# A change to a kernel

A Trainium2 kernel in Tile for eight cores. Each change is traced through the code before it is run; then its result is given, and at the end why.

## The inputs

From the reference program:

~~~python
D_MODEL = 2048
BATCH = 1
SEQ = 256
DEPTH = 2
N_A_LAYERS = (DEPTH + 1) // 2
N_B_LAYERS = DEPTH - N_A_LAYERS
RET_HEADS = 8
RET_DK = D_MODEL // RET_HEADS
RET_DV = 2 * RET_DK
RET_VDIM = RET_HEADS * RET_DV
RET_CHUNK = 128
ROPE_BASE = 10000.0
GN_EPS = 1e-5
ATT_HEADS = 16
ATT_DH = D_MODEL // ATT_HEADS
MOBA_BLOCK = 256
MOBA_TOPK = 3
MOBA_QCHUNK = 16
REL_BUCKETS = 32
REL_MAX_DIST = 1024
D_FF = 4 * D_MODEL
PLE_DIM = 256
RMS_EPS = 1e-6
NEG_INF = -1e30
kernel_name = "yoco_retention_moba_hybrid"
_drawn_inputs = setup_float32
def setup_float32(seed: int = 0) -> dict:
    key = jax.random.key(0)
    ks = jax.random.split(key, 20)
    f32 = jnp.float32
    def normal(k, shape, fan_in):
        return jax.random.normal(k, shape, f32) * (fan_in ** -0.5)
    def gain(k, shape):
        return 1.0 + 0.02 * jax.random.normal(k, shape, f32)
    ret_cols = 2 * D_MODEL + 2 * RET_VDIM
    return {
        "x": jax.random.normal(ks[0], (BATCH, SEQ, D_MODEL), f32),
        "p": jax.random.normal(ks[1], (DEPTH, BATCH, SEQ, PLE_DIM), f32),
        "ret_norm_g": gain(ks[2], (N_A_LAYERS, D_MODEL)),
        "ret_w_in": normal(ks[3], (N_A_LAYERS, D_MODEL, ret_cols), D_MODEL),
        "ret_w_out": normal(ks[4], (N_A_LAYERS, RET_VDIM, D_MODEL), RET_VDIM),
        "kv_norm_g": gain(ks[5], (D_MODEL,)),
        "w_kv": normal(ks[6], (D_MODEL, 2 * D_MODEL), D_MODEL),
        "att_norm_g": gain(ks[7], (N_B_LAYERS, D_MODEL)),
        "att_w_q": normal(ks[8], (N_B_LAYERS, D_MODEL, D_MODEL), D_MODEL),
        "att_w_o": normal(ks[9], (N_B_LAYERS, D_MODEL, D_MODEL), D_MODEL),
        "rel_bias": 0.5 * jax.random.normal(ks[10], (REL_BUCKETS, ATT_HEADS), f32),
        "mlp_norm_g": gain(ks[11], (DEPTH, D_MODEL)),
        "mlp_w_up": normal(ks[12], (DEPTH, D_MODEL, D_FF), D_MODEL),
        "mlp_w_down": normal(ks[13], (DEPTH, D_FF, D_MODEL), D_FF),
        "ple_norm_g": gain(ks[14], (DEPTH, D_MODEL)),
        "ple_w_up": normal(ks[15], (DEPTH, PLE_DIM, D_MODEL), PLE_DIM),
        "ple_w_gate": normal(ks[16], (DEPTH, D_MODEL, D_MODEL), D_MODEL),
        "final_norm_g": gain(ks[17], (D_MODEL,)),
    }
def setup_float32(seed=0):
    import zlib
    import numpy as np
    out = dict(_drawn_inputs(seed))
    spreads = {}
    factors = {'kv_norm_g': 8.0,
     'att_norm_g': 8.0,
     'mlp_norm_g': 2.77,
     'ple_norm_g': 42.32,
     'final_norm_g': 8.08}
    for name, (base, spread) in spreads.items():
        noise = np.random.default_rng([zlib.crc32(name.encode()), seed]).standard_normal(out[name].shape)
        drawn = base * np.exp(spread * noise) if base else spread * noise
        out[name] = __import__('jax').numpy.asarray(drawn.astype(out[name].dtype))
    for name, factor in factors.items():
        out[name] = (out[name] * factor).astype(out[name].dtype)
    return out
def setup_inputs():
    return {k: jnp.asarray(v).astype(jnp.bfloat16) for k, v in setup_float32(0).items()}
~~~

## The kernel

This version passes the check below. Parts that the changes do not touch are left out, as marked.

~~~python
import heapq
import math
import numpy as np
import ml_dtypes
import concourse.bass as bass
from concourse import mybir
A8 = ("core_a", "core_b", "hbm")
BF = mybir.dt.bfloat16
F32 = mybir.dt.float32
FH = mybir.dt.float16
U32 = mybir.dt.uint32
I32 = mybir.dt.int32
ACT = mybir.ActivationFunctionType
OP = mybir.AluOpType
AX = mybir.AxisListType
G = [list(range(8))]
ET = mybir.EngineType
def input_shard_spec():
    return {
        "ret_w_out": (None, A8, None),
        "att_w_q": (None, None, A8),
        "att_w_o": (None, None, A8),
# ... lines 23 to 31 left out
    half = 128
# ... lines 33 to 55 left out
def kernel(tc, ins, outs):
    nc = tc.nc
    out = outs[0]
    V, S, T, PL, SY = nc.vector, nc.scalar, nc.tensor, nc.gpsimd, nc.sync
# ... lines 60 to 64 left out
    wscr = nc.dram_tensor("t5_scratch", [2, 384], BF)
    pid = SY.partition_id()
    clk = [0.0]
# ... lines 68 to 77 left out
    ):
        def mm_tile(name):
            return pp.tile([128, 512], F32, name=name, tag="mm")
        def sm_tile(shape, dt, name):
            return pq.tile(shape, dt, name=name, tag="sm")
        ts, tt, stt = V.tensor_scalar, V.tensor_tensor, V.scalar_tensor_tensor
        def defer(ns, fn):
            seq[0] += 1
            heapq.heappush(pend, (clk[0] + ns, seq[0], fn))
        def run_due():
            while pend and pend[0][0] <= clk[0]:
                heapq.heappop(pend)[2]()
        def pm(out_, lhsT, rhs, **kw):
            T.matmul(out_, lhsT, rhs, **kw)
            clk[0] += 0.514 * int(np.prod(rhs.shape[1:]))
        def ptr(out_, in_, eye_):
            T.transpose(out_, in_, eye_)
            clk[0] += 66
        def mm(out_, lhsT, rhs, **kw):
            run_due()
            pm(out_, lhsT, rhs, **kw)
        def idle_to(t):
            n = int((t - clk[0]) * 0.75 / 131)
            if n >= 3:
                ps = mm_tile("idle")
                for _ in range(n):
                    T.matmul(ps[:, 0:256], warm[:, 0:128], warm[:], start=True, stop=True)
            clk[0] = max(clk[0], t)
        def until(flag):
            while not flag():
                due, _, fn = heapq.heappop(pend)
                idle_to(due)
                fn()
# ... lines 111 to 113 left out
        def need(ev):
            until(lambda: ev.ready is not None)
            while pend and pend[0][0] <= ev.ready:
                due, _, fn = heapq.heappop(pend)
                idle_to(due)
                fn()
            idle_to(ev.ready)
            return ev.tile
# ... lines 122 to 124 left out
        def wdma(out_, in_):
# ... lines 126 to 133 left out
            if gate_dep:
                tc.add_manual_dep(
# ... lines 136 to 140 left out
            if dep is not None:
                tc.add_manual_dep(
# ... lines 143 to 148 left out
        warm = cp.tile([128, 256], BF, name="warm")
        V.memset(warm[:], 0.0)
        eye = cp.tile([128, 128], BF, name="eye")
        SY.dma_start(out=eye[:], in_=eye_d[:, :])
        graw = cp.tile([64, 128], BF, name="graw")
        xt = ap_.tile([128, 2, 2048], BF, name="xt", tag="xt")
        x3 = ins["x"][0].rearrange("(h p) d -> p h d", p=128)
        win = ins["ret_w_in"][0].rearrange("(k p) n -> p k n", p=128)
        wqk = wp.tile([128, 16, 512], BF, name="wqk", tag="W0")
        wv = wp.tile([128, 16, 512], BF, name="wv", tag="W1")
        wg = wp.tile([128, 16, 512], BF, name="wg", tag="W2")
# ... lines 160 to 162 left out
        trig = cp.tile([128, 512], FH, name="trig")
        dec = cp.tile([128, 256], FH, name="dec")
# ... lines 165 to 180 left out
        xs = ap_.tile([128, 2, 256], BF, name="xs")
        SY.dma_start(out=xs[:], in_=x3[:, :, bass.ds(pid * 256, 256)])
        b16 = cp.tile([128, 514], BF, name="b16")
        J, oneh, one1 = b16[:, 0:128], b16[0:32, 128:512], b16[:, 512:513]
        rel = cp.tile([32, 2], BF, name="rel")
        pin = ap_.tile([128, 4, 256], BF, name="pin")
        pup = cp.tile([128, 4, 256], BF, name="pup")
        gfin = cp.tile([128, 256], BF, name="gfin")
        def load_small():
            SY.dma_start(out=b16[:], in_=b16_d[:, :])
            SY.dma_start(out=rel[:], in_=ins["rel_bias"][:, :])
            SY.dma_start(out=graw[16:32, :], in_=ins["kv_norm_g"].rearrange("(k p) -> k p", p=128))
            SY.dma_start(out=graw[32:48, :], in_=ins["att_norm_g"][0].rearrange("(k p) -> k p", p=128))
            SY.dma_start(out=graw[48:52, :], in_=ins["mlp_norm_g"].rearrange("l (k p) -> (l k) p", p=128))
            SY.dma_start(out=graw[52:56, :], in_=ins["ple_norm_g"].rearrange("l (k p) -> (l k) p", p=128))
        def load(dst, src, nk, cols, kstep=2, cstep=256):
            for c0 in range(0, cols, cstep):
                for k0 in range(0, nk, kstep):
                    wdma(dst[:, k0 : k0 + kstep, c0 : c0 + cstep], src[:, k0 : k0 + kstep, c0 : c0 + cstep])
        def kpn(a):
            return a.rearrange("(k p) n -> p k n", p=128)
        ups, dns, gates = [], [], []
        def load_up(layer, tags):
            src = kpn(ins["mlp_w_up"][layer])
            for i in range(2):
                t = wp.tile([128, 16, 512], BF, name=f"up{layer}{i}", tag=tags[i])
                load(t, src[:, :, 512 * i : 512 * i + 512], 16, 512)
                ups.append(t)
        def load_dn0(tags):
            src = ins["mlp_w_down"][0].rearrange("(r k p) n -> p (r k) n", p=128, k=8)
            for i in range(2):
                t = wp.tile([128, 8, 1024], BF, name=f"dn0{i}", tag=tags[i])
                for c in range(0, 1024, 256):
                    for k in (0, 4):
                        wdma(t[:, k : k + 4, c : c + 256], src[:, bass.ds(pid * 8 + k, 4), 1024 * i + c : 1024 * i + c + 256])
                dns.append(t)
        def load_dn1(tags):
            src = ins["mlp_w_down"][1].rearrange("(r g m p) n -> g p r m n", r=8, g=2, p=128)
            for g in range(2):
                t = wp.tile([128, 32, 256], BF, name=f"dn1{g}", tag=tags[g])
                for r in range(8):
                    wdma(t[:, 4 * r : 4 * r + 4, :], src[g, :, r, :, bass.ds(pid * 256, 256)])
                dns.append(t)
        def load_gate(layer):
            t = wp.tile([128, 16, 256], BF, name=f"gate{layer}", tag=["G0", "W2"][layer])
            load(t, kpn(ins["ple_w_gate"][layer]), 16, 256)
            gates.append(t)
        wo = wp.tile([128, 4, 2048], BF, name="wo", tag="W3")
        load_small()
        load(wo, kpn(ins["ret_w_out"][0]), 4, 2048)
        def load_p(l):
            sl = slice(2 * l, 2 * l + 2)
            SY.dma_start(out=pin[:, sl, :], in_=ins["p"][l, 0].rearrange("(h p) d -> p h d", p=128))
            SY.dma_start(out=pup[:, sl, :], in_=ins["ple_w_up"][l].rearrange("(k p) n -> p k n", p=128))
        load_p(0)
        load_up(0, ["U0", "U1"])
        def rsqrt(x, nm, between=()):
            between = list(between)
            def other():
                if between:
                    between.pop(0)()
            n = x.shape[1]
            y = kp.tile([128, n], F32, name="ry" + nm, tag=f"ry{n}", bufs=8)
            a = kp.tile([128, n], F32, name="ra" + nm, tag=f"ra{n}", bufs=4)
            cols = [slice(i, i + 1) for i in range(n)]
            ts(y[:].bitcast(I32), x.bitcast(I32), -0.5, float(0x5F3759DF), OP.mult, OP.add)
            other()
            for c in (3.0, 12.0):
                for i in cols:
                    stt(a[:, i], y[:, i], x[:, i], y[:, i], OP.mult, OP.mult)
                other()
                for i in cols:
                    stt(y[:, i], a[:, i], c, y[:, i], OP.subtract, OP.mult)
                if c == 3.0:
                    other()
            while between:
                other()
            return y
        def mean_sq(ev, nm, scale, eps):
            ms = kp.tile([128, 1], F32, name="ms" + nm, tag="ms", bufs=4)
            ev, c = (ev[1], 64) if isinstance(ev, tuple) else (ev, 128)
            n = ev.shape[2] - c
            mj = kp.tile([128, 8, n], F32, name="mj" + nm, tag=f"mj{n}", bufs=4)
            ts(mj[:], ev[:, :, c : c + n], scale, eps, OP.mult, OP.add, accum_out=ms[:])
            return ms
        def scaled_rsqrt(ev, nm, half):
            return rsqrt(mean_sq(ev, nm, cA[:, half : half + 1], cB[:, half : half + 1])[:], nm)
        block = []
        def close_block():
            if block:
                block.pop()[0].__exit__(None, None, None)
        def open_block(dests):
            close_block()
            cm = tc.collective(replica_groups=G, shared_outs=[d for _, d in dests], sems=len(dests), stream=f"s{len(opened) % 2}")
            opened.append(1)
            cc = cm.__enter__()
            block.append((cm, cc, {n: (sem, d) for sem, (n, d) in zip(cc.sems, dests)}))
        opened = []
        def exchange(ev, name, src, lat, **pattern):
            _, cc, dests = block[0]
            recv, dst = dests.pop(name)
            inc = cc.remote_dma_broadcast_einops(dst, src, remote_sem=recv, **(pattern or dict(repeat="R p f -> S p R f")))
            cc.wait_inc(recv, inc, acquire=[dst], **(dict(acquire_for_writing=[src]) if pattern else {}))
            ev.trigger = cc.last_trigger
            ev.tile = dst
            ev.ready = clk[0] + lat
        def ev_dest(name, half, n=129):
            return name, kp.tile([128, 8, n], F32, name=name, tag=f"ev{half}", bufs=2)[:]
        def ev_split(name, half):
            t = kp.tile([128, 8, 129], F32, name=name, tag=f"ev{half}", bufs=2)[:].rearrange("p r f -> p (r f)")
            return [(name + "ab"[i], t[:, a:b].rearrange("p (r f) -> p r f", r=8)) for i, (a, b) in enumerate(((0, 512), (512, 1032)))]
        def big(name, tag, shape=(2, 8, 256), dt=FH):
            return ap_.tile([128, *shape], dt, name=name, tag=tag)
        class Send:
            def __init__(self, h, half, nm, dt, gcol, tscale, split=False):
                self.split = split
                self.h, self.half, self.nm, self.dt, self.gcol, self.tscale = h, half, nm, dt, gcol, tscale
                self.pay = kp.tile([128, 129], F32, name="pay" + nm, tag=f"pay{half}")
                self.first = Ev()
                self.sq = kp.tile([128, 2, 128], BF, name="sq" + nm, tag="sq", bufs=3)
            def part(self, m):
                o = self.pay[:].bitcast(self.dt)[:, m * 128 : m * 128 + 128]
                S.activation(self.sq[:, m, :], self.h[:, m, :], ACT.Square)
                if self.gcol is None:
                    tt(o, self.h[:, m, :], self.tscale, OP.mult)
                else:
                    stt(o, self.h[:, m, :], gT[:, self.gcol + m : self.gcol + m + 1], self.tscale, OP.mult, OP.mult)
                if self.split and m == 0:
                    exchange(self.first, "ev" + self.nm + "a", self.pay[:, 0:64], 3300)
            def go(self, delay, after=None):
                ev = Ev()
                def fin():
                    ss = sm_tile([128, 1], F32, "ss" + self.nm)
                    for m in range(2):
                        pm(ss[:], self.sq[:, m, :], one1, start=(m == 0), stop=(m == 1))
                    S.copy(self.pay[:, 128:129], ss[:])
                    if self.split:
                        exchange(ev, "ev" + self.nm + "b", self.pay[:, 64:129], 2200)
                        ev.tile = (self.first.tile, ev.tile)
                    else:
                        exchange(ev, "ev" + self.nm, self.pay[:], 3300)
                    if after is not None:
                        after()
                defer(delay, fin)
                return ev
        def bcast(s, nm, keep=False):
            dt = F32 if keep else FH
            dg = kp.tile([128, 128], dt, name="dg" + nm, tag="dgf" if keep else "dg", bufs=2)
            ts(dg[:], eyef if keep else eyeh[:], s, None, OP.mult)
            sb = cp.tile([128, 128], F32, name="sb" + nm) if keep else kp.tile([128, 128], F32, name="sb" + nm, tag="sb", bufs=6)
            def fin():
                pb = sm_tile([128, 128], F32, "pb" + nm)
                pm(pb[:], ones[:] if keep else onesh[:], dg[:], start=True, stop=True)
                S.copy(sb[:], pb[:])
            return sb, fin
        def rhs_of(ev, k):
            if isinstance(ev, tuple):
                return ev[k % 2].bitcast(FH)[:, k // 2, 0:128]
            return ev.bitcast(FH)[:, k // 2, (k % 2) * 128 : (k % 2) * 128 + 128]
# ... lines 340 to 342 left out
        gT = cp.tile([128, 64], F32, name="gT")
# ... lines 344 to 346 left out
        eyef32 = cp.tile([128, 128], F32, name="eyef32")
        V.tensor_copy(eyef32[:], eye[:])
        eyef = eyef32[:]
        ones = cp.tile([128, 128], F32, name="ones")
        V.memset(ones[:], 1.0)
        eyeh = cp.tile([128, 128], FH, name="eyeh")
        V.tensor_copy(eyeh[:], eye[:])
        onesh = cp.tile([128, 128], FH, name="onesh")
        V.memset(onesh[:], 1.0)
        xT = ap_.tile([128, 16, 256], BF, name="xT", tag="xT")
        ssq4 = cp.tile([128, 2, 4], F32, name="ssq4")
        junk = ap_.tile([128, 2, 2048], BF, name="junk", tag="ub0")
        def x_transposes(c):
            tp = [sm_tile([128, 2, 256], BF, f"tp{c}{e}") for e in range(2)]
            for j in range(4):
                for h in range(2):
                    k = 4 * c + j
                    ptr(tp[j % 2][:, j // 2, h * 128 : h * 128 + 128], xt[:, h, k * 128 : k * 128 + 128], eye[:])
            for j in range(4):
                k = 4 * c + j
                if j % 2:
                    S.activation(xT[:, k, :], tp[1][:, j // 2, :], ACT.Copy, scale=gT[:, k : k + 1])
                else:
                    ts(xT[:, k, :], tp[0][:, j // 2, :], gT[:, k : k + 1], None, OP.mult)
        def x_squares(c):
            cs = slice(512 * c, 512 * c + 512)
            S.activation(junk[:, 0, cs], xt[:, 0, cs], ACT.Square, accum_out=ssq4[:, 0, c : c + 1])
            stt(junk[:, 1, cs], xt[:, 1, cs], 1.0, xt[:, 1, cs], OP.mult, OP.mult, accum_out=ssq4[:, 1, c : c + 1])
        qp = [mm_tile("qp"), mm_tile("kp")]
        ssq = cp.tile([128, 2], F32, name="ssq")
# ... lines 377 to 397 left out
        s0h = cp.tile([128, 2], F32, name="s0h")
        ts(s0h[:], s0[:], 0.5, None, OP.mult)
        s0v = cp.tile([128, 2], F32, name="s0v")
        ts(s0v[:], s0[:], 1.0 / 16, None, OP.mult)
        tt0 = cp.tile([128, 2], F32, name="tt0")
# ... lines 403 to 413 left out
        def rotary():
            rw = ap_.tile([128, 4, 2, 256], F32, name="rw", tag="ub1")
# ... lines 416 to 421 left out
            for i in range(2):
# ... lines 423 to 426 left out
                r = ap_.tile([128, 2, 256], FH, name=f"rot{i}", tag=f"rot{i}")
# ... lines 428 to 432 left out
        t2 = cp.tile([128, 2], F32, name="t2")
        tt(t2[:], tt0[:], tt0[:], OP.mult)
        cA = cp.tile([128, 2], F32, name="cA")
        cB = cp.tile([128, 2], F32, name="cB")
        cE = cp.tile([128, 2], F32, name="cE")
        cF = cp.tile([128, 2], F32, name="cF")
        ts(cE[:], t2[:], 1024.0 / 2048, None, OP.mult)
        ts(cF[:], t2[:], 1024e-6, None, OP.mult)
        cC = cp.tile([128, 2], F32, name="cC")
        cD = cp.tile([128, 2], F32, name="cD")
# ... lines 443 to 447 left out
        def scores0():
            qT, kT = rot
            scA, scB = mm_tile("scA"), mm_tile("scB")
            for c in range(2):
                pm(scA[:, 0:256], kT[:, c, 0:128], qT[:, c, :], start=(c == 0), stop=(c == 1))
            for c in range(2):
                pm(scB[:, 0:128], kT[:, c, 128:256], qT[:, c, 128:256], start=(c == 0), stop=(c == 1))
            sA = ap_.tile([128, 256], FH, name="sA")
            sB = ap_.tile([128, 128], FH, name="sB")
            tt(sA[:], scA[:, 0:256], dec[:], OP.mult)
            tt(sB[:], scB[:, 0:128], dec[:, 0:128], OP.mult)
            scored.extend([sA, sB])
# ... lines 460 to 463 left out
        vt = ap_.tile([128, 2, 512], FH, name="vt")
# ... lines 465 to 468 left out
        st2 = cp.tile([128, 2, 6], F32, name="st2")
        mv2 = cp.tile([128, 2, 2], F32, name="mv2")
        ve2 = cp.tile([128, 2], F32, name="ve2")
        nb2 = cp.tile([128, 2], F32, name="nb2")
# ... lines 473 to 488 left out
        def ret_yn(i):
            yns[i] = kp.tile([128, 512], FH, name=f"yn{i}", tag="k1", bufs=8)
            S.activation(yns[i][:], ys[i][:], ACT.Identity, scale=gn[0][:, i : i + 1], bias=nb2[:, i : i + 1])
        class RetGate:
            def __init__(self, h):
                self.h, self.turned = h, 0
                self.th = kp.tile([128, 512], FH, name=f"th{h}", tag="k1", bufs=8)
                self.yg = kp.tile([128, 512], FH, name=f"yg{h}", tag="k1", bufs=8)
                self.po = kp.tile([128, 512], FH, name=f"po{h}", tag="k1", bufs=8)
                self.nm = f"1{h}"
# ... lines 499 to 510 left out
                def turn():
                    tp = sm_tile([128, 256], FH, f"otp{h}{c}")
                    for i in range(2):
                        ptr(tp[:, i * 128 : i * 128 + 128], yg[:, 256 * c + i * 128 : 256 * c + i * 128 + 128], eyeh[:])
                    if c == 0:
                        S.copy(self.po[:, cs], tp[:])
                    else:
                        V.tensor_copy(self.po[:, cs], tp[:])
                    self.turned += 1
# ... lines 520 to 540 left out
            def total(self):
                rs, nm, half = need(self.rs), self.nm, self.h
                h = ap_.tile([128, 2, 128], F32, name="h" + nm, tag=f"h{half}", bufs=2)
# ... lines 544 to 566 left out
        G_KV, G_ATT, G_MLP, G_PLE = 16, 32, 48, 52
        xsT = ap_.tile([128, 2, 256], BF, name="xsT")
# ... lines 569 to 574 left out
        pT = ap_.tile([128, 2, 2, 256], BF, name="pT")
        def small_p(l):
            tpp = mm_tile(f"tpp{l}")[:].bitcast(BF).rearrange("p (c m t) -> p c m t", c=2, m=2)[:, 0]
            for h in range(2):
                for k in range(2):
                    ptr(tpp[:, k, h * 128 : h * 128 + 128], pin[:, 2 * l + h, k * 128 : k * 128 + 128], eye[:])
            S.copy(pT[:, l], tpp)
            pu = late[f"pu{l}"] = ap_.tile([128, 2, 256], FH, name=f"pu{l}")
            def fin():
                pp0 = mm_tile(f"pp{l}")
                for i in range(2):
                    sl = slice(i * 128, i * 128 + 128)
                    for k in range(2):
                        a, b = (pup[:, k, sl], pT[:, 0, k, :]) if l == 0 else (pT[:, 1, k, sl], pup[:, 2 + k, :])
                        pm(pp0[:, i * 256 : i * 256 + 256], a, b, start=(k == 0), stop=(k == 1))
                S.activation(pu[:].rearrange("p m t -> p (m t)"), pp0[:], ACT.Copy, scale=0.5)
            defer(1200 + 800 * l, fin)
# ... lines 592 to 594 left out
        wvec = cp.tile([2, 384], BF, name="wvec")
# ... lines 596 to 599 left out
        Tb = cp.tile([128, 2, 256], BF, name="Tb")
        SY.dma_start(out=Tb[:], in_=bass.AP(wscr, 0, [[1, 128], [384, 2], [1, 256]]))
        wkv = wp.tile([128, 16, 512], BF, name="wkv", tag="W2")
        wqo = wp.tile([128, 2, 16, 256], BF, name="wqo", tag="W3")
        kvsrc = kpn(ins["w_kv"])
        def load_kv(j):
            for k0 in range(0, 16, 4):
                wdma(wkv[:, k0 : k0 + 4, 256 * j : 256 * j + 256], kvsrc[:, k0 : k0 + 4, bass.ds(pid * 256 + 2048 * j, 256)])
# ... lines 608 to 611 left out
        def load_rest():
            limit[0] = 5
            load_p(1)
            load(wqo[:, 1, 0:4], wosrc[:, 0:4], 4, 256)
        wosrc = kpn(ins["att_w_o"][0])
        def load_more(after):
            gate_dep.append(after)
            load(wqo[:, 1, 4:16], wosrc[:, 4:16], 12, 256)
            load_up(1, ["U0", "U1"])
        def load_last(after):
            limit[0] = 6
            gate_dep.append(after)
            load_dn1(["W0", "W1"])
            load_gate(1)
            SY.dma_start(out=gfin[:], in_=bass.AP(ins["final_norm_g"], 0, [[0, 128], [1, 256]]))
        def out_proj(og_ev, w, nk, per, resid, half, nm, gcol, after=None):
            og = need(og_ev)
            pss = [mm_tile(f"op{m}" + nm) for m in range(2)]
            h = ap_.tile([128, 2, 128], F32, name="h" + nm, tag=f"h{half}", bufs=2)
# ... lines 631 to 645 left out
        def mlp_scale(et, half, nm):
            ms = mean_sq(et, "m" + nm, cC[:, half : half + 1], cD[:, half : half + 1])
            V.reciprocal(ms[:], ms[:])
            sb, fin = bcast(ms[:], "m" + nm)
            def done():
                fin()
                scales[nm] = sb
            defer(2000, done)
        def mlp_up(ev, up, half, g, nm, gather):
            et = need(ev)
            if g == 0:
                mlp_scale(et, half, nm)
            r = kp.tile([128, 512], FH, name=f"r{g}" + nm, tag="k1", bufs=8)
            u = kp.tile([128, 512], FH, name=f"u{g}" + nm, tag="k1", bufs=8)
            todo = []
            for m2 in range(2):
# ... lines 662 to 671 left out
                sl = slice(m2 * 256, m2 * 256 + 256)
                S.activation(r[:, sl], ps[:, 0:256], ACT.Relu, scale=1.0 / 16)
                if not gather:
                    tt(u[:, sl], r[:, sl], r[:, sl], OP.mult)
                    continue
                todo.append(sl)
                if m2:
                    until(lambda: nm in scales)
                if nm in scales:
                    for sl in todo:
                        tt(u[:, sl], r[:, sl], r[:, sl], OP.mult)
                        u3, sb = u[:, sl].rearrange("p (m t) -> p m t", m=2), scales[nm]
                        tt(u3, u3, sb[:].unsqueeze(1).to_broadcast([128, 2, 128]), OP.mult)
                    todo = []
            if not gather:
                return u
            ua = Ev()
            def send():
                exchange(ua, f"ua{g}" + nm, u[:], 4500)
# ... lines 691 to 694 left out
        class Down:
            def __init__(self, layer, half, hprev):
                nm = self.nm = f"2{layer}{half}"
                self.layer, self.half, self.hprev = layer, half, hprev
                self.t = None if layer else kp.tile([128, 2, 128], F32, name="t" + nm, tag="k1", bufs=8)
                self.h = ap_.tile([128, 2, 128], F32, name="h" + nm, tag=f"h{half}", bufs=2)
                self.snd = Send(self.h, half, nm, FH, G_PLE + 2 * layer, tb[half][:], split=bool(layer and half))
            def tail(self, ps, m):
                stt(self.h[:, m, :], ps[:, 0:128], 256.0, self.hprev[:, m, :], OP.mult, OP.add)
                self.snd.part(m)
                if m == 1:
                    return self.h, self.snd.go(800)
# ... lines 707 to 719 left out
            def partial(self, us, dn, hooks={}):
                part = parts[self.half][:, 0]
                for g in range(8):
# ... lines 723 to 735 left out
                    if g % 2 == 0:
                        self.copied = V.tensor_copy(part[:, g, :], ps[:, 0:256])
                    else:
                        S.copy(part[:, g, :], ps[:, 0:256])
                if 8 in hooks:
                    hooks[8]()
                self.rs = Ev()
                exchange(self.rs, "rs" + self.nm, part, 3200, rearrange="R p S f -> S p R f")
            def total(self):
                rs, gate = need(self.rs), Gate0(self.half, self.h)
                pss = [mm_tile(f"sum{m}" + self.nm) for m in range(2)]
                for m in range(2):
                    for r in range(8):
                        mm(pss[m][:, 0:128], eyeh[:], rs[:, r, m * 128 : m * 128 + 128], start=(r == 0), stop=(r == 7))
                for m in range(2):
                    stt(self.t[:, m, :], pss[m][:, 0:128], 256.0, scales["a" + "AB"[self.half]][:], OP.mult, OP.mult)
                for m in range(2):
                    tt(self.h[:, m, :], self.t[:, m, :], self.hprev[:, m, :], OP.add)
                for m in range(2):
                    self.snd.part(m)
                gate.ev = self.snd.go(1150, gate.arriving)
                return gate
        class Gate0:
            def __init__(self, half, hprev):
                self.half, self.hprev, self.nm = half, hprev, f"g0{half}"
                self.ev, self.done, self.auto = None, False, True
            def arriving(self):
                nm, half = self.nm, self.half
                self.pu = late["pu0"][:, :, half * 128 : half * 128 + 128]
                self.hp = kp.tile([128, 2, 128], F32, name="hp" + nm, tag="k1", bufs=8)
                tt(self.hp[:], self.hprev[:], self.pu, OP.add)
                if self.auto:
                    defer(self.ev.ready + 100 - clk[0], self.scale)
            def scale(self):
                nm = self.nm
                s = scaled_rsqrt(self.ev.tile, nm, self.half)
                self.sb, fin0 = bcast(s[:], nm)
                def fin():
                    fin0()
                    self.done = True
                defer(2450 + max(0, self.ev.ready - clk[0]), fin)
            def products(self):
                nm = self.nm
                et = need(self.ev)
                pss = [mm_tile(f"z{m}" + nm) for m in range(2)]
                z = kp.tile([128, 2, 128], F32, name="z" + nm, tag="k1", bufs=8)
                self.th = kp.tile([128, 2, 128], FH, name="th" + nm, tag="k1", bufs=8)
                todo = []
                for m in range(2):
                    for k in range(16):
                        mm(pss[m][:, 0:128], gates[0][:, k, m * 128 : m * 128 + 128], rhs_of(et, k), start=(k == 0), stop=(k == 15))
                    todo.append(m)
                    if m:
                        until(lambda: self.done)
                    if self.done:
                        for i in todo:
                            tt(z[:, i, :], pss[i][:, 0:128], self.sb[:], OP.mult)
                        for i in todo:
                            S.activation(self.th[:, i, :], z[:, i, :], ACT.Tanh, scale=0.5)
                        todo = []
            def rest(self, after=None):
                nm, half = self.nm, self.half
                h = ap_.tile([128, 2, 128], F32, name="h" + nm, tag=f"h{half}", bufs=2)
                snd = Send(h, half, "3" + nm, FH, None, tb[half][:])
                t = kp.tile([128, 2, 128], FH, name="t" + nm, tag="k1", bufs=8)
                for m in range(2):
                    tt(t[:, m, :], self.th[:, m, :], self.pu[:, m, :], OP.mult)
                for m in range(2):
                    tt(h[:, m, :], t[:, m, :], self.hp[:, m, :], OP.add)
                for m in range(2):
                    snd.part(m)
                return h, snd.go(1600 if half == 0 else 1750, after)
        kTa = ap_.tile([128, 2, 256], FH, name="kTa", tag="rot0")
        va = ap_.tile([128, 2, 256], FH, name="va", tag="rot1")
        wkvh, wqh = wkv[:].bitcast(FH), wqo[:].bitcast(FH)[:, 0]
        def fold(dst, src, c, k, act):
            g = gT[:, c + k : c + k + 1]
            if act:
                S.activation(dst, src, ACT.Copy, scale=g)
            else:
                ts(dst, src, g, None, OP.mult)
        def fold_q(k, t):
            defer(t, lambda: fold(wqh[:, k, :], wqo[:, 0, k, :], G_ATT, k, k % 3 == 2))
        def fold_early():
            for k in range(16):
                defer(5300 + 150 * k, lambda k=k: fold(wkvh[:, k, 0:256], wkv[:, k, 0:256], G_KV, k, k % 2 == 1))
            for k in range(8):
                fold_q(k, 9100 + 200 * k)
        def fold_late():
            for k in range(8, 16):
                fold_q(k, 100 + 220 * (k - 8))
            for k in range(16):
                defer(2000 + 220 * k, lambda k=k: fold(wkvh[:, k, 256:512], wkv[:, k, 256:512], G_KV, k, k % 2 == 1))
        class Attn:
            def __init__(self, ev, half):
                self.half, self.nm, self.nb = half, f"at{half}", half + 1
                self.et = need(ev)
                self.s = scaled_rsqrt(self.et, self.nm, half)
                self.sb, fin = bcast(self.s[:], self.nm)
                defer(1900, fin)
                self.ao = Ev()
                self.v_at = self.held = None
            def k(self):
                half, nm = self.half, self.nm
                ps = mm_tile("k" + nm)
                for m in range(2):
                    for k in range(16):
                        mm(ps[:, m * 128 : m * 128 + 128], wkvh[:, k, m * 128 : m * 128 + 128], rhs_of(self.et, k), start=(k == 0), stop=(k == 15))
                run_due()
                tt(kTa[:, :, half * 128 : half * 128 + 128], ps[:, 0:256].rearrange("p (m t) -> p m t", m=2), self.sb[:].unsqueeze(1).to_broadcast([128, 2, 128]), OP.mult)
            def q(self, after=None):
                nm, nk = self.nm, 128 * self.nb
                q = kp.tile([128, 2, 128], FH, name="q" + nm, tag="qT")
                for m in range(2):
                    ps = mm_tile(f"q{m}" + nm)
                    for k in range(16):
                        mm(ps[:, 0:128], wqh[:, k, m * 128 : m * 128 + 128], rhs_of(self.et, k), start=(k == 0), stop=(k == 15))
                    stt(q[:, m, :], ps[:, 0:128], 128.0 ** -0.5, self.sb[:], OP.mult, OP.mult)
                def scores():
                    sc = mm_tile("sc" + nm)
                    for hd in range(2):
                        o = sc[:, hd * 256 : hd * 256 + nk]
                        pm(o, q[:, hd, :], kTa[:, hd, 0:nk], start=True, stop=False)
                        pm(o, J, Tb[:, hd, 256 - nk : 256], start=False, stop=True)
                    scv = sc[:].rearrange("p (c t) -> p c t", c=2)[:, :, 0:nk]
                    mx = kp.tile([128, 2], F32, name="mx" + nm, tag="mx")
                    V.tensor_reduce(mx[:], scv, AX.X, OP.max, negate=True)
                    sm = kp.tile([128, 2], F32, name="sm" + nm, tag="smx")
                    P = kp.tile([128, 2, 256], FH, name="P" + nm, tag="k1", bufs=8)
                    dg = kp.tile([128, 2, 128], FH, name="dgP" + nm, tag="dgP")
                    for hd in range(2):
                        S.activation(P[:, hd, 0:nk], scv[:, hd, :], ACT.Exp, bias=mx[:, hd : hd + 1], accum_out=sm[:, hd : hd + 1])
                    def norm():
                        V.reciprocal(sm[:], sm[:])
                        for hd in range(2):
                            ts(dg[:, hd, :], eyeh[:], sm[:, hd : hd + 1], None, OP.mult)
                        if after is not None:
                            after()
                    defer(1300, norm)
                    defer(2100, lambda: self.probs(P, dg))
                defer(450, scores)
            def v(self):
                nm = self.nm
                ps = mm_tile("v" + nm)
                for k in range(16):
                    mm(ps[:, 0:256], rhs_of(self.et, k), wkvh[:, k, 256:512], start=(k == 0), stop=(k == 15))
                S.activation(va[:, self.half, :], ps[:, 0:256], ACT.Copy, scale=self.s[:])
                self.v_at = clk[0] + 450
                if self.held is not None:
                    defer(450, lambda: self.out(self.held))
            def probs(self, P, dg):
                nm, nb = self.nm, self.nb
                tp = mm_tile("ptp" + nm)
                for hd in range(2):
                    for b in range(nb):
                        c = (hd * nb + b) * 128
                        pm(tp[:, c : c + 128], P[:, hd, b * 128 : b * 128 + 128], dg[:, hd, :], start=True, stop=True)
                PT = kp.tile([128, 4, 128], FH, name="PT" + nm, tag="k1", bufs=8)
                S.copy(PT[:, 0 : 2 * nb, :].rearrange("p c t -> p (c t)"), tp[:, 0 : 2 * nb * 128])
                defer(450 + 150 * nb, lambda: self.out(PT))
            def out(self, PT):
                if self.v_at is None:
                    self.held = PT
                    return
                nm, nb, half = self.nm, self.nb, self.half
                o = mm_tile("pv" + nm)
                for hd in range(2):
                    for b in range(nb):
                        pm(o[:, hd * 128 : hd * 128 + 128], va[:, b, hd * 128 : hd * 128 + 128], PT[:, hd * nb + b, :], start=(b == 0), stop=(b == nb - 1))
                pa = kp.tile([128, 256], FH, name="pa" + nm, tag="pa")
                S.copy(pa[:], o[:, 0:256])
                exchange(self.ao, "ao" + nm, pa[:], 3200)
                if half:
                    open_block([ev_dest("ev41", 1)] + [(f"ua{g}bA", big(f"ua{g}bA", f"ub{g}", (8, 512))[:]) for g in range(2)])
        class Gate1:
            def __init__(self, ev, h5, half):
                self.ev, self.h5, self.half, self.nm, self.fe = ev, h5, half, f"g1{half}", Ev()
                self.pu = late["pu1"][:, half, :]
                self.cols = [slice(0, 160), slice(160, 256)]
                self.pss = [None, None]
            def turn(self):
                self.htp = mm_tile("htp" + self.nm)
                for m in range(2):
                    ptr(self.htp[:, m * 128 : m * 128 + 128], self.h5[:, m, :], eyef)
                self.hp = kp.tile([128, 256], F32, name="hp" + self.nm, tag="k1", bufs=8)
            def residual(self):
                tt(self.hp[:], self.htp[:, 0:256], self.pu, OP.add)
            def scale(self, between=()):
                nm, half = self.nm, self.half
                self.et = et = need(self.ev)
                self.sh = rsqrt(mean_sq(et, nm, cE[:, half : half + 1], cF[:, half : half + 1])[:], nm, between)
            def prod(self, c, et, ks):
                if self.pss[c] is None:
                    self.pss[c] = mm_tile(f"z{c}" + self.nm)
                cs = self.cols[c]
                for k in ks:
                    mm(self.pss[c][:, 0 : cs.stop - cs.start], rhs_of(et, k), gates[1][:, k, cs], start=(k == 0), stop=(k == 15))
            def early(self, first):
                et = (need(first), None)
                for c in range(2):
                    self.prod(c, et, range(0, 16, 2))
            def products(self, ks=range(16)):
                nm, half, pu = self.nm, self.half, self.pu
                z = kp.tile([128, 256], FH, name="z" + nm, tag="k1", bufs=8)
                t = kp.tile([128, 256], FH, name="t" + nm, tag="k1", bufs=8)
                h6 = self.h6 = kp.tile([128, 256], F32, name="h6" + nm, tag="k1", bufs=8)
                self.pay = pay = kp.tile([128, 130], F32, name="fpay" + nm, tag=f"pay{half}")
                steps = []
                for c, cs in enumerate(self.cols):
                    self.prod(c, self.et, ks)
                    S.activation(z[:, cs], self.pss[c][:, 0 : cs.stop - cs.start], ACT.Tanh, scale=self.sh[:])
                    steps.append(
                        [
                            lambda cs=cs: tt(t[:, cs], z[:, cs], pu[:, cs], OP.mult),
                            lambda cs=cs: tt(h6[:, cs], t[:, cs], self.hp[:, cs], OP.add),
                            lambda cs=cs: stt(pay[:].bitcast(FH)[:, cs], h6[:, cs], tt0[:, half : half + 1], gfin[:, cs], OP.mult, OP.mult),
                        ]
                    )
                return steps
            def squares(self):
                jk = kp.tile([128, 256], BF, name="jk" + self.nm, tag="jk")
                for c, cs in enumerate(self.cols):
                    S.activation(jk[:, cs], self.h6[:, cs], ACT.Square, accum_out=self.pay[:, 128 + c : 129 + c])
            def send(self, i):
                exchange(self.fe, f"fev{self.nm}{i}", self.pay[:, [slice(0, 80), slice(80, 130)][i]], 4500)
                self.fe.tile = self.whole
            def dest(self):
                name, self.whole = ev_dest("fev" + self.nm, self.half, 130)
                return [(name + "0", self.whole[:, :, 0:80]), (name + "1", self.whole[:, :, 80:130])]
        def finish(ev, half, other=None):
            nm = f"fin{half}"
            et = need(ev)
            if half:
                x = mean_sq(et, nm, cA[:, 1:2], cB[:, 1:2])
                s = kp.tile([128, 1], F32, name="s" + nm, tag="sfin")
                S.activation(s[:], x[:], ACT.Sqrt, scale=1.0 / 256)
                other()
                V.reciprocal(s[:], s[:])
            else:
                s = scaled_rsqrt(et, nm, half)
            o = ap_.tile([128, 8, 256], BF, name="o" + nm, tag=f"ub{half}")
            src = et.bitcast(FH)
            def store(eng, a, b):
                eng.dma_start(
                    out=out[0, half * 128 : half * 128 + 128, 256 * a : 256 * b],
                    in_=o[:, a:b, :].rearrange("p r f -> p (r f)"),
                )
            def rest():
                ts(o[:, 2:6, :], src[:, 2:6, 0:256], s[:], None, OP.mult)
                store(SY, 2, 6)
            ts(o[:, 0:2, :], src[:, 0:2, 0:256], s[:], None, OP.mult)
            S.activation(o[:, 6:8, :], src[:, 6:8, 0:256], ACT.Copy, scale=s[:])
            store(SY, 0, 2)
            store(S, 6, 8)
# ... lines 990 to 994 left out
        retB.partial()
        defer(4200, retB.total)
        up, dn = ups[0:2], dns[0:2]
        usA = [mlp_up(e1A, up, 0, 0, "aA", False)]
        usA.append(mlp_up(e1A, up, 0, 1, "aA", False))
        h1B, e1B = retB.out
        usB = [mlp_up(e1B, up, 1, 0, "aB", False)]
        parts = [big(f"parts{h}", f"ub{h}") for h in range(2)]
        aod, evx = big("aod", "xT"), ap_.tile([128, 2, 8, 129], F32, name="evx", tag="xt")
# ... lines 1004 to 1020 left out
        def sum_a():
            r["g"] = dA.total()
        def gate_a():
            r["h3"], r["e3"] = r["g"].rest(fold_late)
        defer(3300, sum_a)
        fold_early()
        usB.append(mlp_up(e1B, up, 1, 1, "aB", False))
        load_rest()
        dB.partial(usB, dn, {3: lambda: r["g"].products(), 4: gate_a})
        load_more(dB.copied)
        h3A, e3A = r["h3"], r["e3"]
        def sum_b():
            r["gB"] = dB.total()
            r["gB"].auto = False
        defer(3300, sum_b)
        aA = Attn(e3A, 0)
        aA.k()
        until(lambda: "gB" in r)
        gB = r["gB"]
        aA.q(gB.scale)
        aA.v()
        gB.products()
        small_p(1)
        h3B, e3B = gB.rest()
        h4A, e4A = out_proj(aA.ao, wqo[:, 1], 16, 2, h3A, 0, "40", G_MLP + 2)
        aB = Attn(e3B, 1)
        load_last(e3B.trigger)
# ... lines 1048 to 1053 left out
        h4B, e4B = out_proj(aB.ao, wqo[:, 1], 16, 2, h3B, 1, "41", G_MLP + 2, later)
        uaA.append(mlp_up(e4A, up, 0, 1, "bA", True))
        open_block(
            [
# ... lines 1058 to 1062 left out
        )
        uaB.append(mlp_up(e4B, up, 1, 0, "bB", True))
        uaB.append(mlp_up(e4B, up, 1, 1, "bB", True))
        d = Down(1, 0, h4A)
        d.gathered(uaA, dn, 0)
# ... lines 1068 to 1072 left out
        gA.residual()
        gA.scale()
        h5B, e5B = d.gathered(uaB, dn, 1)
        gB = Gate1(e5B, h5B, 1)
        first, second = gA.products()
        for f in first:
            f()
        until(lambda: e5B.ready is not None)
        open_block(gA.dest() + gB.dest())
        gA.send(0)
        gB.turn()
        gB.early(d.snd.first)
        gB.scale(second)
        gB.residual()
        gA.squares()
        gA.send(1)
        for pair in zip(*gB.products(range(1, 16, 2))):
            for f in pair:
                f()
        gB.squares()
        root = kp.tile([128, 1], F32, name="root", tag="sfin")
        S.activation(root[:], ones[:, 0:1], ACT.Sqrt)
        gB.send(0)
        gB.send(1)
        close_block()
        rest = finish(gA.fe, 0)
        finish(gB.fe, 1, rest)
        until(lambda: not pend)
~~~

## The check

Each version is built for the chip and then run in the instruction-level simulator with its race detector on. The run must end, and the outputs must be finite and agree with the reference within bounds. A version can fail by a data race, a semaphore race, a deadlock, NaN or inf, wrong values, a read of memory that it has not written, or a refusal by the build. The simulator fills memory that was never written with NaN and refuses most reads of bytes that still belong to an earlier tile. Tile gives a tile its slot at its first write; tiles of one tag take their slots in the order in which the code first writes them, while other ready work may be reordered; a deadlock over slots is found when the kernel is built.

## Change 1, to the kernel above

~~~diff
--- before.py
+++ after.py
@@ -766,14 +766,14 @@
                 tt(self.hp[:], self.hprev[:], self.pu, OP.add)
                 if self.auto:
                     defer(self.ev.ready + 100 - clk[0], self.scale)
-            def scale(self):
-                nm = self.nm
-                s = scaled_rsqrt(self.ev.tile, nm, self.half)
+            def scale(self, between=(), lat=2450):
+                nm, half = self.nm, self.half
+                s = rsqrt(mean_sq(self.ev.tile, nm, cA[:, half : half + 1], cB[:, half : half + 1])[:], nm, between)
                 self.sb, fin0 = bcast(s[:], nm)
                 def fin():
                     fin0()
                     self.done = True
-                defer(2450 + max(0, self.ev.ready - clk[0]), fin)
+                defer(lat + max(0, self.ev.ready - clk[0]), fin)
             def products(self):
                 nm = self.nm
                 et = need(self.ev)
@@ -863,16 +863,25 @@
                     sm = kp.tile([128, 2], F32, name="sm" + nm, tag="smx")
                     P = kp.tile([128, 2, 256], FH, name="P" + nm, tag="k1", bufs=8)
                     dg = kp.tile([128, 2, 128], FH, name="dgP" + nm, tag="dgP")
+                    self.rb = kp.tile([128, 256], F32, name="rb" + nm, tag="rb")
                     for hd in range(2):
                         S.activation(P[:, hd, 0:nk], scv[:, hd, :], ACT.Exp, bias=mx[:, hd : hd + 1], accum_out=sm[:, hd : hd + 1])
-                    def norm():
-                        V.reciprocal(sm[:], sm[:])
-                        for hd in range(2):
-                            ts(dg[:, hd, :], eyeh[:], sm[:, hd : hd + 1], None, OP.mult)
-                        if after is not None:
-                            after()
-                    defer(1300, norm)
-                    defer(2100, lambda: self.probs(P, dg))
+                    norm = [lambda: V.reciprocal(sm[:], sm[:])]
+                    norm += [lambda hd=hd: ts(dg[:, hd, :], eyeh[:], sm[:, hd : hd + 1], None, OP.mult) for hd in range(2)]
+                    def spread():
+                        ps = sm_tile([128, 256], F32, "rbp" + nm)
+                        pm(ps[:], onesh[:], dg[:].rearrange("p c t -> p (c t)"), start=True, stop=True)
+                        S.copy(self.rb[:], ps[:])
+                    def late_norm():
+                        for f in norm:
+                            f()
+                        defer(600, spread)
+                    if after is not None:
+                        after([lambda: None] * 2 + norm)
+                        defer(2600, spread)
+                    else:
+                        defer(1300, late_norm)
+                    defer(1500, lambda: self.probs(P))
                 defer(450, scores)
             def v(self):
                 nm = self.nm
@@ -883,13 +892,13 @@
                 self.v_at = clk[0] + 450
                 if self.held is not None:
                     defer(450, lambda: self.out(self.held))
-            def probs(self, P, dg):
+            def probs(self, P):
                 nm, nb = self.nm, self.nb
                 tp = mm_tile("ptp" + nm)
                 for hd in range(2):
                     for b in range(nb):
                         c = (hd * nb + b) * 128
-                        pm(tp[:, c : c + 128], P[:, hd, b * 128 : b * 128 + 128], dg[:, hd, :], start=True, stop=True)
+                        pm(tp[:, c : c + 128], P[:, hd, b * 128 : b * 128 + 128], eyeh[:], start=True, stop=True)
                 PT = kp.tile([128, 4, 128], FH, name="PT" + nm, tag="k1", bufs=8)
                 S.copy(PT[:, 0 : 2 * nb, :].rearrange("p c t -> p (c t)"), tp[:, 0 : 2 * nb * 128])
                 defer(450 + 150 * nb, lambda: self.out(PT))
@@ -903,7 +912,7 @@
                     for b in range(nb):
                         pm(o[:, hd * 128 : hd * 128 + 128], va[:, b, hd * 128 : hd * 128 + 128], PT[:, hd * nb + b, :], start=(b == 0), stop=(b == nb - 1))
                 pa = kp.tile([128, 256], FH, name="pa" + nm, tag="pa")
-                S.copy(pa[:], o[:, 0:256])
+                tt(pa[:], o[:, 0:256], self.rb[:], OP.mult)
                 exchange(self.ao, "ao" + nm, pa[:], 3200)
                 if half:
                     open_block([ev_dest("ev41", 1)] + [(f"ua{g}bA", big(f"ua{g}bA", f"ub{g}", (8, 512))[:]) for g in range(2)])
@@ -1037,7 +1046,7 @@
         aA.k()
         until(lambda: "gB" in r)
         gB = r["gB"]
-        aA.q(gB.scale)
+        aA.q(lambda steps: gB.scale(steps, 1900))
         aA.v()
         gB.products()
         small_p(1)
~~~

### Trace

1. The hunks in order.
 - `Gate0.scale` gains `between` and `lat`. It inlines the body of `scaled_rsqrt`, passes `between` to `rsqrt`, and defers its `fin` by `lat`.
 - `Attn.q`/`scores` gains `self.rb` ([128,256] F32, tag "rb", 1 KiB per partition). `norm` becomes a list of three closures. A new `spread` takes a PSUM tile of tag "sm", does one matmul and writes `self.rb` with `S.copy`. `after` is now called at once with five steps, then `defer(2600, spread)`. Otherwise `late_norm` runs at 1300 and `spread` 600 later. `probs` moves from 2100 to 1500.
 - `probs` drops `dg` and multiplies by `eyeh`.
 - `out` replaces `S.copy(pa[:], o[:, 0:256])` with `tt(pa[:], o[:, 0:256], self.rb[:], OP.mult)`.
 - The call becomes `aA.q(lambda steps: gB.scale(steps, 1900))`.

2. Is `self.ev.tile` set when `gB.scale` runs, now 1300 earlier? `dB.total` ends with `self.snd.go(1150, gate.arriving)`, and `until(lambda: "gB" in r)` precedes `aA.q`. The q loop issues 2 x 16 `mm` of 128 columns at 65.8 each, 2105 in all, and each `mm` calls `run_due`. The send's `fin`, due 1150 after `go`, therefore runs before q ends, and `exchange` sets `ev.tile`. `scores` comes 450 later still. This closes.

3. Do all five `between` steps run, in order? `rsqrt` calls `other()` after the first `ts`, twice in the 3.0 pass and once in the 12.0 pass, four in all. Those take the two empty lambdas, the reciprocal and dg for head 0. `while between: other()` then takes dg for head 1. `sm` is written by the two Exp activations, issued in `scores` before `after(...)`. The pre-loaded list holds no lost step.

4. Is the arithmetic the same? `probs` now gives PT[j,t] = P[t,j]. `spread` gives rb[p, hd*128+t] = sum over q of 1 * dg[q,hd,t] = 1/sum[t]. `o` holds head hd at columns hd*128..+127 with t along the free dimension. The product equals the old normalised one, and exponentials of at most about 1 fit fp16. The values agree, provided `rb` is filled before it is used.

5. Operands. `ps` in `spread` is 256 fp32 = 1024 bytes, inside one 2 KiB bank; `onesh` and `dg` are both FH. The new `tt` has one PSUM input and one SBUF input, and the Trainium skill's PSUM page allows VectorE at most one tensor input from PSUM. The output `pa` is in SBUF. These are legal.

6. Who writes `self.rb` before `out` reads it? The only writer is `S.copy(self.rb[:], ps[:])` in `spread`. For `aA`, writer and reader are both emitted from the heap `pend`, ordered by due time, so the due times must be worked out. Call the end of q's matmuls Q. `defer(450, scores)` is due at Q+450, and `aA.v()` starts at Q with 16 `mm` of 256 columns, 131.6 each.
 - Before trip k=4 the clock is Q+526, so `run_due` runs `scores`.
 - `scores` issues four `pm` of 128 columns (nk = 128 as nb = 1), 263 in all. Call the clock after them T = Q+789.
 - At T: `defer(2600, spread)` is due at T+2600, and `defer(1500, ...probs)` at T+1500.
 - `gB.scale` contains no `pm`, so T does not move between those lines.

7. When does `probs` run? Twelve `mm` of `v` remain, 1579. Before trip k=15 the clock is T+1447, so `probs` is not due. `v` ends at T+1579, sets `self.v_at`, and finds `self.held` None. Next is `gB.products()`, whose `need(self.ev)` or first `mm` pops `probs`. The latest case for `gB.ev.ready` is `go` at q's start: 1150 + 3300 after it, about Q+2345 = T+1556, so `need` adds no idle time past T+1579. `probs` thus runs at about T+1579. With nb = 1 it issues two `pm` of 128, 132 in all, then `defer(450 + 150 * nb, ...)` = 600. `out` is due at about T+2311.

8. Can something hold `out` past T+2600? The `if self.v_at is None` guard is the only hold, and `v_at` was set at T+1579. The hold is gone. Other pending entries on the printed lines are `fold` closures without `pm`, the send's `fin` (two one-column products, about 1) and the scale's `fin` (66, due at T+1900 or later, after `probs` has already fixed the due time of `out`). The margin is about 290. Even an exactly punctual `probs` gives T+1500+132+600 = T+2232. The heap pops `out` first.

9. What does `out` then emit? In `gB.products` each `mm` is 65.8 and calls `run_due`; after about nine of them the clock passes T+2311 and `out(PT)` runs. It does the `pv` matmuls, then `tt(pa[:], o[:, 0:256], self.rb[:], OP.mult)`. At that point `spread` has not been traced, so no instruction has written `rbat0`. A dependency can only be drawn to an earlier write, and there is none. `spread`, about 290 later, appears as a writer after the reader. The multiply reads a tile with no bytes of its own. If it were let through, the bytes would be NaN or another tile's data, sent straight on by `exchange(self.ao, ...)`.

10. Does the other half have it? For `aB`, whose call is among lines left out, the `else` branch with no `after` would put `late_norm` at 1300 and `spread` near 1900. `out` there is due near 1500 + 263 + 750 = 2513. Writer first: that half closes.

11. Is there a data race on `rb` or a lost wait besides? The removed `S.copy` took its wait on the `pv` products with it; the new `tt` reads the same `o` and gets that dependency from Tile. The send's trigger follows `pa`'s write as before. Nothing more is found here.

12. Weighing: the algebra, operands and the earlier `scale` call hold up. The fault is one of trace order in the first attention half: a 2600 delay for the only writer of `rb` against about 2311 for its reader. It is fixed when the program is traced, so it holds on every schedule. The likeliest forecast is a refused read of never-written memory. A lesser possibility is that the reader waits for a slot that only the later write would give, showing as a deadlock in the build, or that NaN is reported. Some lines that could add clock time are left out, so a small chance of passing remains.

Verdict before the run: it reads memory that it has not written, or goes out of bounds (chance of passing: 8 in 100).

### Result

The version read memory that it had not written, or went out of bounds.

~~~text
concourse.bass_interp.WorkerFailure: Worker process crashed during simulation: 1 (exit code 1), 3 (exit code 1), 8 (exit code 1)
Worker 1 raised RuntimeError: Attempt to read data for sbuf tensor rbat0_1912 (id: 153) accessed memory that's uninitialized
(The other workers' errors are in this exception's `raised`, and on stderr.)
~~~

## Trying a fix

Steps 6 to 9 found this: `rbat0_1912` in worker 1's message is `self.rb` of `aA`, read by `out` before `spread` writes it. Workers 3 and 8 also crashed, without their text here. `spread` must fall due before T+2232, the earliest `out`; 2100 does that.

~~~diff
--- before.py
+++ after.py
@@ -879,5 +879,5 @@
                     if after is not None:
                         after([lambda: None] * 2 + norm)
-                        defer(2600, spread)
+                        defer(2100, spread)
                     else:
                         defer(1300, late_norm)
~~~

Both delays count from T, and `out` cannot fall due before 1500 + 132 + 600 = 2232, so the heap pops `spread` first even when both are late. In the other half `spread` comes 600 after `late_norm`, `out` over 1000 after `probs`. No tile or space is added. A second fault hidden behind the read is the main risk, and a small one. Chance of passing: 86 in 100.

The patched version passed the check.

The run confirms that emitting `spread` sooner closes the read and that no second fault showed; the patched version was not run on a chip. It cures the fault: T+2100 lies below the lower bound T+2232, so Tile draws the true dependency. "must fall due before T+2232" is too strong: any due time below the actual one of `out`, about T+2311, or a hold in `out` would do. The forecast's "other half" guesses at a left-out call. 500 of the delay before the product is given up.

## Why change 1 failed

Both ends of `rb` are emitted from the heap `pend` in due-time order, and Tile can order a read only after a write already emitted. The change made `spread`, the only writer, due at T+2600 and `out`, the reader, due at about T+2311, so the read was emitted first with no write to depend on. Before the change `norm`, due at 1300, wrote `dg` ahead of `probs`, due at 2100 from the same clock.

A chip would be harmed too: the multiply would scale by whatever bytes lay there and `exchange` would send the product on (not run).

The trace in hindsight. The forecast was right. Steps 6 to 9 decided it, and the due times of `spread` and `out` hold when recounted, with a margin of 289. Step 7's latest `ev.ready` is slightly low: the send's `fin`, due at 1150, is popped only before the next `mm`, at about 1185, so `ev.ready` can be about T+1591. `need` still pops `probs` before it idles, so the due time of `out` does not change. Step 12's doubt between a refused read and other symptoms is settled by the message. Step 10 rested on a left-out line for the second half's call; the message names only the first half's tile, and the patched version passed with that half unchanged. Step 8's hold by `v_at` was rightly closed.

To carry over. When a change moves a factor from an early producer to a late consumer and both are emitted from a timed queue, add up the due times of the writer and the reader, and look for a flag that forces the write to be emitted first or a lower bound on the reader's due time that the writer's stays below.
